# A change to a kernel

A Trainium2 kernel in Tile. Each change is traced through the code before it is run; then its result is given, and at the end why.

## The inputs

From the reference program:

~~~python
D_MODEL = 1024
BATCH = 1
SEQ = 512
DEPTH = 1
CONF_DIM = D_MODEL
CONF_KERNEL = 31
SSM_EXPAND = 2
SSM_INNER = SSM_EXPAND * D_MODEL
SSM_HEAD_DIM = 64
SSM_HEADS = SSM_INNER // SSM_HEAD_DIM
SSM_GROUPS = 4
SSM_STATE = 128
SSM_CONV = 5
SSM_CHUNK = 128
SSM_CONV_CH = SSM_INNER + 2 * SSM_GROUPS * SSM_STATE
IN_SPLITS = (2 * CONF_DIM, SSM_INNER, SSM_INNER, SSM_GROUPS * SSM_STATE,
             SSM_GROUPS * SSM_STATE, SSM_HEADS, SSM_HEADS, D_MODEL, D_MODEL)
IN_COLS = sum(IN_SPLITS)
N_EXPERTS = 32
TOP_K = 4
D_FF = D_MODEL
SWIGLU_ALPHA = 1.702
SWIGLU_LIMIT = 7.0
MOE_BLOCK = 128
EPS = 1e-6
kernel_name = "hybrid_conformer_ssd_moe_encoder"
~~~

The reference program's inputs, by name, type and shape:

~~~text
x: float32 [1, 512, 1024]
c: float32 [1, 1024]
ada_w: float32 [1, 1024, 6144]
ada_b: float32 [1, 6144]
norm_mix_g: float32 [1, 1024]
w_in: float32 [1, 1024, 9280]
conf_dw_w: float32 [1, 31, 1024]
conf_dw_b: float32 [1, 1024]
conf_ln_g: float32 [1, 1024]
conf_ln_b: float32 [1, 1024]
conf_out_w: float32 [1, 1024, 1024]
conf_out_b: float32 [1, 1024]
ssm_conv_w: float32 [1, 5, 3072]
ssm_conv_b: float32 [1, 3072]
dt_bias_f: float32 [1, 32]
dt_bias_b: float32 [1, 32]
a_log_f: float32 [1, 32]
a_log_b: float32 [1, 32]
ssm_d: float32 [1, 32]
ssm_norm_g: float32 [1, 2048]
ssm_out_w: float32 [1, 2048, 1024]
w_o: float32 [1, 1024, 1024]
norm_ffn_g: float32 [1, 1024]
router_w: float32 [1, 1024, 32]
router_b: float32 [1, 32]
w_gu: float32 [1, 32, 1024, 2048]
b_gu: float32 [1, 32, 2048]
w_down: float32 [1, 32, 1024, 1024]
b_down: float32 [1, 32, 1024]
final_ada_w: float32 [1024, 2048]
final_ada_b: float32 [2048]
final_norm_g: float32 [1024]
~~~

## The kernel

This version passes the check below. Parts that the changes do not touch are left out, as marked.

~~~python
import math
from contextlib import ExitStack
import concourse.bass as bass
import concourse.tile as tile
from concourse import mybir
from concourse._compat import with_exitstack
F32 = mybir.dt.float32
F32R = mybir.dt.float32r
BF16 = mybir.dt.bfloat16
I32 = mybir.dt.int32
U32 = mybir.dt.uint32
AF = mybir.ActivationFunctionType
ALU = mybir.AluOpType
PSUM = bass.MemoryType.PSUM
DRAM = bass.MemoryType.DRAM
P = 128
T = 512
NT = T // P
D = 1024
KT = D // P
HEADS = 32
HD = 64
NG = 4
HG = HEADS // NG
CONF_K = 31
SSM_K = 5
NE = 32
TOPK = 4
DFF = 1024
EPS = 1e-6
ALPHA = 1.702
LIMIT = 7.0
C_CONF_A, C_CONF_G, C_Z, C_XS, C_B, C_C, C_DT, C_GC, C_GS = (
    0, 1024, 2048, 4096, 6144, 6656, 7168, 7232, 8256)
@with_exitstack
def encoder_layer_kernel(ctx: ExitStack, tc: tile.TileContext, a, out):
    nc = tc.nc
    V, S, G, PE = nc.vector, nc.scalar, nc.gpsimd, nc.tensor
    const = ctx.enter_context(tc.tile_pool(name="const", bufs=1))
    dram = ctx.enter_context(tc.tile_pool(name="dram", bufs=1, space=DRAM))
    def rows_to_all(ap):
        n = ap.shape[-1]
        return bass.AP(tensor=ap.tensor, offset=ap.offset, ap=[[0, P], [1, n]])
    ones = const.tile([P, P], F32, name="ones")
    V.memset(ones, 1.0)
    ident = const.tile([P, P], F32, name="ident")
    upper = const.tile([P, P], F32, name="upper")
    lower = const.tile([P, P], F32, name="lower")
# ... lines 49 to 53 left out
    mhalf = const.tile([P, NT], F32, name="mhalf")
    V.memset(mhalf, -0.5)
    sel = const.tile([2 * HEADS, HEADS], F32R, name="sel")
    V.tensor_add(sel, ident[:2 * HEADS, :HEADS], ident[:2 * HEADS, HEADS:2 * HEADS])
    selw = const.tile([P, HEADS], F32, name="selw")
# ... lines 59 to 62 left out
    dconst = dense.enter_context(tc.tile_pool(name="dconst", bufs=1))
    onesd = dconst.tile([P, P], F32, name="onesd")
    V.memset(onesd, 1.0 / D)
    ps = dense.enter_context(tc.tile_pool(name="ps", bufs=1, space=PSUM, reuse_waits="tile"))
    wp = dense.enter_context(tc.tile_pool(name="wp", bufs=1, reuse_waits="tile"))
    sb = dense.enter_context(tc.tile_pool(name="sb", bufs=1, reuse_waits="tile"))
    sb1 = dense.enter_context(tc.tile_pool(name="sb1", bufs=1, reuse_waits="tile"))
    sb0 = start.enter_context(tc.tile_pool(name="sb0", bufs=1, reuse_waits="tile", side="right"))
    def bank(tag, name, shape=(P, T)):
        bufs = {"mm": 3, "arg": 1, "cv": 1, "ss": 3}[tag]
        return ps.tile(list(shape), F32, tag=tag, bufs=bufs, name=name)
    NWRAW, NWS = 2, 3
    nsplit = [0]
    def wload(src, dims, name):
        raw = wp.tile([P] + dims, F32, tag="raw", bufs=NWRAW, name=name + "_raw")
        nc.sync.dma_start(raw, src)
        return raw, dims, name
    def wsplit(loaded):
        raw, dims, name = loaded
        hi = wp.tile([P] + dims, F32R, tag="hi", bufs=NWS, name=name + "_hi")
        lo = wp.tile([P] + dims, F32R, tag="lo", bufs=NWS, name=name + "_lo")
        S.copy(hi, raw)
        nsplit[0] += 1
        (G if nsplit[0] % 2 == 0 else V).tensor_sub(lo, raw, hi.bitcast(F32))
        return hi, lo
    w_in = a["w_in"][0].rearrange("(k p) n -> p k n", p=P)
    w_so = a["ssm_out_w"][0].rearrange("(j k p) n -> p j k n", p=P, k=KT)
    w_co = a["conf_out_w"][0].rearrange("(k p) n -> p k n", p=P)
    def group_tiles(g):
        return ([("B", g), ("C", g)] + [("X", 4 * g + j) for j in range(4)] + [("Z", 4 * g + j) for j in range(4)])
    NTAPS, SSD_END, TAP0, NADA, ADA0, ADA1, ADA2, NSSD, SPLIT, SSD0, DTP = (
        5, 4, 0, (3, 1, 2), 5, 18, 50, 1.8, (6, 6, 4), 3, 2)
    conf_tiles = [(t, i) for i in range(KT) for t in ("a", "g")]
    def weave(x, y):
        out_, x, y = [], list(x), list(y)
        while x or y:
            if x:
                out_.append(x.pop(0))
            if y:
                out_.append(y.pop(0))
        return out_
# ... lines 104 to 107 left out
        tiles = group_tiles(g)
# ... lines 109 to 113 left out
    def src_of(t):
        kind, i = t
        if kind == "co":
            return w_co[:, :, i * P:(i + 1) * P], [KT, P]
        if kind in ("so", "sp"):
            return w_so[:, 0 if kind == "so" else 1, :, i * P:(i + 1) * P], [KT, P]
        if kind == "dt":
            return w_in[:, :, C_DT:C_DT + 2 * HEADS], [KT, 2 * HEADS]
        c0 = {"a": C_CONF_A, "g": C_CONF_G, "X": C_XS, "Z": C_Z, "B": C_B, "C": C_C, "gc": C_GC, "gs": C_GS}[kind]
        return w_in[:, :, c0 + i * P:c0 + (i + 1) * P], [KT, P]
    loaded, parts, halves, ypart, hpart = {}, {}, {}, {}, {}
    def do_load(n):
        if n < len(seq) and n not in loaded and n not in parts:
            src, dims = src_of(seq[n])
            loaded[n] = wload(src, dims, f"w{seq[n][0]}{seq[n][1]}")
    def do_split(n):
        if n < len(seq) and n not in parts:
            parts[n] = wsplit(loaded.pop(n))
    cin = sb0.tile([KT, P], F32, name="cin")
    nc.sync.dma_start(cin, a["c"][0].rearrange("(k p) -> k p", p=P))
    xt = sb0.tile([P, NT, D], F32, name="xt")
    ada_w, ada_b = a["ada_w"][0], a["ada_b"][0]
    prm0 = sb0.tile([3 * KT, P], F32, name="prm0")
    nc.scalar.dma_start(prm0[0:KT, :], a["norm_mix_g"][0].rearrange("(k p) -> k p", p=P))
    nc.scalar.dma_start(prm0[KT:, :], ada_b[0:2 * D].rearrange("(k p) -> k p", p=P))
    for tt in range(NT):
        nc.sync.dma_start(xt[:, tt, :], a["x"][0, tt * P:(tt + 1) * P, :])
    araws = {}
    for q in range(2):
        for h in range(2):
            for k in range(KT):
                raw = sb0.tile([P, T], F32, tag="araw", bufs=8, name=f"ada{q}{h}_{k}")
# ... lines 146 to 150 left out
    cact = sb0.tile([KT, P], F32, name="cact")
    S.activation(cact, cin, AF.Tanh, scale=0.5)
    V.scalar_tensor_tensor(cact, cact, 1.0, cin, ALU.add, ALU.mult)
    V.tensor_scalar(cact, cact, 0.5, None, ALU.mult)
# ... lines 155 to 157 left out
    cT = const.tile([P, KT], F32, name="cT")
    V.tensor_copy(cT, pc[:, :KT])
    pm0 = dconst.tile([P, 3 * KT], F32, name="pm0")
    V.tensor_copy(pm0, pc[:, 32:56])
    V.tensor_scalar(pm0[:, 2 * KT:], pm0[:, 2 * KT:], 1.0, None, ALU.add)
    ssq = sb0.tile([P, NT], F32, name="ssq")
    rstd = sb0.tile([P, NT], F32, name="rstd")
    junk = sb0.tile([P, D], F32, name="junk")
    for tt in range(NT):
        S.activation(junk, xt[:, tt, :], AF.Square, accum_out=ssq[:, tt:tt + 1])
    S.activation(rstd, ssq, AF.Copy, bias=EPS, scale=1.0 / D)
    G.tensor_tensor(rstd, rstd, mhalf, ALU.pow)
    for tt in range(NT):
        S.activation(xt[:, tt, :], xt[:, tt, :], AF.Copy, scale=rstd[:, tt:tt + 1])
    xTs = []
    for k in range(KT):
        pt = bank("mm", f"xT{k}")
        for tt in range(NT):
            PE.transpose(pt[:, tt * P:(tt + 1) * P], xt[:, tt, k * P:(k + 1) * P], ident)
        xT = sb0.tile([P, T], F32, name=f"xTs{k}")
# ... lines 178 to 181 left out
    uh = [sb.tile([P, T], F32R, tag="U", bufs=16, name=f"uh{k}") for k in range(KT)]
    ul = [sb.tile([P, T], F32R, tag="U", bufs=16, name=f"ul{k}") for k in range(KT)]
    KH = KT // 2
    def u_half(q):
        accs = [sb0.tile([P, T], F32, tag="acc", bufs=4, name=f"acc{q}{h}") for h in range(2)]
# ... lines 187 to 194 left out
        sh1 = const.tile([P, KH], F32, name=f"sh1{q}")
        sg1 = const.tile([P, KH], F32, name=f"sg1{q}")
# ... lines 197 to 199 left out
        for j in range(KH):
            k = q * KH + j
            xT = xTs[k]
            S.activation(uh[k], xT, AF.Identity, scale=sg1[:, j:j + 1], bias=sh1[:, j:j + 1])
            V.tensor_scalar(xT, xT, sg1[:, j:j + 1], sh1[:, j:j + 1], ALU.mult, ALU.add)
            last = V.tensor_sub(ul[k], xT, uh[k].bitcast(F32))
        return last
    def product_part(n, ks, pt):
        t = seq[n]
        hi, lo = parts[n]
        if t[0] == "dt":
            pt = pt[:2 * HEADS]
        for k in ks:
            rh, rl = (hpart[k] if t[0] == "co" else ypart[k] if t[0] == "so" else ypart[KT + k] if t[0] == "sp"
                      else (uh[k], ul[k]))
            PE.matmul(pt, hi[:, k, :], rh, start=(k == 0 and t[0] != "sp"), stop=False)
            PE.matmul(pt, hi[:, k, :], rl, start=False, stop=False)
            PE.matmul(pt, lo[:, k, :], rh, start=False, stop=(k == KT - 1 and t[0] != "so"))
        return pt
# ... lines 219 to 226 left out
    prm1 = sb0.tile([NP1, D], F32, name="prm1")
# ... lines 228 to 230 left out
    prm2 = sb0.tile([6, 3072], F32, name="prm2")
    nc.gpsimd.dma_start(prm2[0:5, :], a["ssm_conv_w"][0])
    nc.gpsimd.dma_start(prm2[5:6, :], a["ssm_conv_b"][0][None, :])
    prm3 = sb0.tile([16, P], F32, name="prm3")
    nc.gpsimd.dma_start(prm3, a["ssm_norm_g"][0].rearrange("(k p) -> k p", p=P))
    dtb = dconst.tile([P, 2, HEADS], F32, name="dtb")
    alog = dconst.tile([P, 2, HEADS], F32, name="alog")
    drow = dconst.tile([P, HEADS], F32, name="drow")
# ... lines 239 to 243 left out
    c2 = dconst.tile([P, 24, 6], F32, name="c2")
# ... lines 245 to 248 left out
    ssm_ng = dconst.tile([P, 16], F32, name="ssm_ng")
    S.copy(ssm_ng, pp[:, 160:176])
    pp = bank("ss", "pp1")
    c1 = dconst.tile([P, KT, NP1], F32, name="c1")
# ... lines 253 to 259 left out
    sbs = mixer.enter_context(tc.tile_pool(name="sbs", bufs=1, reuse_waits="tile", side="right"))
    shared = {"th", "HC", "m1", "lnsum", "lnmu", "araw", "adacc"}
    HCB, DMB = 8, 3
    def w512(tag, bufs, name, dt_=F32):
        return (sb1 if tag in shared else sbs).tile([P, T], dt_, tag=tag, bufs=bufs, name=name)
    def small(name, tag=None):
        return sbs.tile([P, NT, 2, HEADS], F32, tag=tag or name, bufs=2 if tag else 1, name=name)
    def bc4(t):
        return t[:, None].to_broadcast([P, NT, 2, HEADS])
    aneg = sbs.tile([P, 2, HEADS], F32, name="aneg")
    dt, dta, cdec, eA, wst, ddt = (small(n) for n in ("dt", "dta", "cdec", "eA", "wst", "ddt"))
    rsrc = [sbs.tile([64, T], F32, name=f"rsrc{d}") for d in range(2)]
    rcol = [sbs.tile([P, T], F32R, name=f"rcol{d}") for d in range(2)]
    rrow = [[sbs.tile([P, 4, P], F32R, name=f"rrow{j}{d}") for d in range(2)] for j in range(2)]
# ... lines 274 to 325 left out
    def conv5(ps_in, ct):
        acc = w512("cv5", 2, f"v{ct}")
        S.activation(acc, ps_in, AF.Identity, scale=c2[:, ct, 2:3], bias=c2[:, ct, 5:6])
        for k in (0, 1, 3, 4):
            s = k - SSM_K // 2
            lo_, hi_ = max(0, -s), T - max(0, s)
            V.scalar_tensor_tensor(acc[:, lo_:hi_], ps_in[:, lo_ + s:hi_ + s], c2[:, ct, k:k + 1],
                                   acc[:, lo_:hi_], ALU.mult, ALU.add)
        return acc
    def silu2(dst, half):
        t = w512("th", 2, "th")
        S.activation(t, half, AF.Tanh)
        V.scalar_tensor_tensor(dst, t, 1.0, half, ALU.add, ALU.mult)
    def transposes(src, name):
        pt = bank("mm", name)
        for c in range(NT):
            PE.transpose(pt[:, c * P:(c + 1) * P], src[:, c * P:(c + 1) * P], ident)
        return pt, pt.rearrange("p (c n) -> p c n", c=NT)
    grp, gates, merged, tl = {}, {}, [], {}
    hcs, m1s = {}, {}
    m1_d = dram.tile([KT, P, T], F32, name="m1_d")
    gs_d = dram.tile([KT, P, T], F32, name="gs_d")
    ysT_d = dram.tile([16, P, T], F32, name="ysT_d")
    def group(g):
        if g not in grp:
            grp[g] = dict(
                bT=w512("bT", 2, f"bT{g}"), cT=w512("cT", 2, f"cT{g}"),
                btm=sbs.tile([P, NT, P], F32, tag="btm", bufs=2, name=f"btm{g}"),
                x=sbs.tile([P, NT, T], F32, tag="XZ", bufs=3, name=f"xtm{g}"))
        return grp[g]
    def post(t, pt):
# ... lines 357 to 382 left out
        elif kind == "Z":
# ... lines 384 to 387 left out
            if j == 0:
                g["z"] = sbs.tile([P, NT, T], F32, tag="XZ", bufs=3, name=f"z{i // 4}")
            pt2, v = transposes(zc, f"zt{i}")
            th = w512("th", 2, "th")
            S.activation(th, pt2, AF.Tanh, scale=0.5)
            V.scalar_tensor_tensor(g["z"][:, :, j * P:(j + 1) * P], th.rearrange("p (c n) -> p c n", c=NT), 1.0, v,
                                   ALU.add, ALU.mult)
        elif kind == "a":
# ... lines 396 to 398 left out
        elif kind == "g":
            th = w512("th", 2, "th")
            S.activation(th, pt, AF.Tanh, scale=0.5)
            V.scalar_tensor_tensor(hcs[i], th, 1.0, hcs[i], ALU.add, ALU.mult)
            conv_ready.append(i)
        elif kind == "gc":
            sg = w512("th", 2, f"sgc{i}")
            S.activation(sg, pt, AF.Tanh, scale=0.5)
            nc.sync.dma_start(m1_d[i], sg)
        elif kind == "gs":
            sg = w512("th", 2, f"sgs{i}")
            S.activation(sg, pt, AF.Tanh, scale=0.5)
            nc.sync.dma_start(gs_d[i], sg)
        elif kind == "sp":
# ... lines 413 to 415 left out
        elif kind == "co":
# ... lines 417 to 421 left out
            h_, l_ = (tl["mg"].tile([P, T], F32R, tag="Y", bufs=16, name=f"m{j}{i}") for j in "hl")
# ... lines 423 to 426 left out
    def head8(t, c, d, h0):
        return t[:, c, d, h0:h0 + HG, None].to_broadcast([P, HG, HD])
    def v8(t):
        return t.rearrange("p (h e) -> p h e", h=HG)
    def ssd(g):
# ... lines 432 to 434 left out
        H = {}
        todo = [(0, 0), (1, 3), (0, 1), (1, 2), (0, 2), (1, 1)]
        prev = {0: None, 1: None}
        def weighted(d, c):
            xw = w512("xw", 2, f"xw{g}{d}{c}")
            G.tensor_mul(v8(xw), v8(xtm[:, c, :]), head8(wst, c, d, h0))
            return xw
# ... lines 442 to 462 left out
        def args(c, half):
            cs = slice(c * P, (c + 1) * P)
            ex = w512("ex", 2, f"ex{g}{c}{half}")
            for d in (0, 1):
                pg = bank("arg", f"arg{g}{c}{half}{d}")
                rr = rrow[half][d]
                for i in range(4):
                    hh = h0 + 4 * half + i
                    S.activation(rr[0:64, i, :], rsrc[d][:, cs], AF.Copy, scale=selw[0:64, hh:hh + 1])
                PE.matmul(pg, rcol[d][:, cs], rr.rearrange("p h i -> p (h i)"), start=True, stop=True)
                if d == 0:
# ... lines 474 to 477 left out
            dm = sbs.tile([P, 4, P], F32, tag="dm", bufs=DMB, name=f"dm{g}{c}{half}")
            for i in range(4):
                hh = h0 + 4 * half + i
                S.activation(dm[:, i, :], upper, AF.Identity, scale=ddt[:, c, 0, hh:hh + 1],
                             bias=dt[:, c, 1, hh:hh + 1])
            dmf = dm.rearrange("p h i -> p (h i)")
            G.tensor_mul(dmf, dmf, ex)
            return dm
        def begin(c):
            cs = slice(c * P, (c + 1) * P)
            pcb = bank("ss", f"cb{g}{c}")
            PE.matmul(pcb[:, :P], bT[:, cs], cTt[:, cs], start=True, stop=True)
            cb = sbs.tile([P, P], F32, tag="cb", bufs=2, name=f"cb{g}{c}")
            S.copy(cb, pcb[:, :P])
            cbd = sbs.tile([P, 1], F32, tag="cbd", bufs=2, name=f"cbd{g}{c}")
            cbj = sbs.tile([P, P], F32, tag="cbj", bufs=1, name=f"cbj{g}{c}")
            V.scalar_tensor_tensor(cbj, cb, 1.0, ident, ALU.mult, ALU.mult, accum_out=cbd)
            deff = sbs.tile([P, HG], F32, tag="deff", bufs=2, name=f"deff{g}{c}")
            V.scalar_tensor_tensor(deff, dt[:, c, 1, h0:h0 + HG], cbd, drow[:, h0:h0 + HG], ALU.mult, ALU.add)
            return cb, deff
        def carried(c, deff):
            acc = w512("yacc", 2, f"yacc{g}{c}")
            G.tensor_mul(v8(acc), v8(xtm[:, c, :]), deff[:, :, None].to_broadcast([P, HG, HD]))
            cs = slice(c * P, (c + 1) * P)
            for d in (0, 1):
                if (d, c) in H:
                    po = bank("ss", f"po{g}{c}{d}")
                    PE.matmul(po, cTt[:, cs], H[d, c], start=True, stop=True)
                    t1 = w512("t1", 2, f"t1{g}{c}{d}")
                    V.tensor_mul(v8(t1), v8(po), head8(eA, c, d, h0))
                    G.tensor_add(acc, acc, t1)
            return acc
        def masked(dm, cb):
            G.tensor_mul(dm, dm, cb[:, None, :].to_broadcast([P, 4, P]))
        def product(c, half, dm, py):
            for i in range(4):
                h = 4 * half + i
                PE.matmul(py[:, h * HD:(h + 1) * HD], dm[:, i, :], xtm[:, c, h * HD:(h + 1) * HD],
                          start=True, stop=True)
        def gated(c, acc, py):
            z = q["z"]
            V.tensor_add(acc, acc, py)
            V.tensor_mul(acc, acc, z[:, c, :])
            sq = sbs.tile([P, 1], F32, tag="sq", bufs=2, name=f"sq{g}{c}")
            yj = w512("t1", 2, f"yj{g}{c}")
            S.activation(yj, acc, AF.Square, accum_out=sq)
            S.activation(sq, sq, AF.Copy, bias=4 * EPS, scale=1.0 / T)
            G.tensor_tensor(sq, sq, mhalf[:, 0:1], ALU.pow)
            S.activation(acc, acc, AF.Copy, scale=sq)
        def out_(c, acc):
            cs = slice(c * P, (c + 1) * P)
            pt = bank("ss", f"yT{g}{c}")
            for j in range(4):
                PE.transpose(pt[:, j * P:(j + 1) * P], acc[:, j * P:(j + 1) * P], ident)
            yT = w512("yT", 1, f"yT{g}{c}")
            S.copy(yT, pt)
            nc.sync.dma_start(ysT_d[4 * g:4 * g + 4, :, cs].rearrange("k p t -> p k t"),
                              yT.rearrange("p (k t) -> p k t", k=4))
# ... lines 536 to 556 left out
    def conv31():
        m = CONF_K // 2
        for i in range(KT):
# ... lines 560 to 563 left out
            acc = hcs[i]
            S.activation(acc, h, AF.Identity, scale=c1[:, i, m:m + 1], bias=c1[:, i, 31:32])
            for k in range(CONF_K):
                s = k - m
# ... lines 568 to 574 left out
    def conf_norm():
# ... lines 576 to 602 left out
        for tt in range(NT):
            PE.matmul(pv[:, tt:tt + 1], sq_[:, tt * P:(tt + 1) * P], onesd[:, 0:1], start=True, stop=True)
        rs4 = sb1.tile([P, NT], F32, name="lnrs4")
        S.activation(rs4, pv[:, :NT], AF.Copy, bias=EPS)
        G.tensor_tensor(rs4, rs4, mhalf, ALU.pow)
        yield False
        pb = bank("ss", "lnrs")
        for tt in range(NT):
# ... lines 611 to 617 left out
        for i in range(KT):
            t = hcs[i]
            V.tensor_mul(t, t, rs)
            S.activation(t, t, AF.Identity, scale=c1[:, i, 32:33], bias=c1[:, i, 33:34])
            silu2(t, t)
            x1_, x2_ = (tl["hp"].tile([P, T], F32R, name=f"ht{j}{i}") for j in "hl")
# ... lines 624 to 627 left out
    ada_d = dram.tile([48, P], F32, name="ada_d")
    adac = sb1.tile([P, 48], F32, name="adac")
# ... lines 630 to 632 left out
        def columns(i, h, acc):
            pt = bank("ss", f"ada{i}{h}")
            for j in range(4):
                PE.matmul(pt[:, j:j + 1], acc[:, j * P:(j + 1) * P], ones[:, 0:1], start=True, stop=True)
            V.tensor_copy(adac[:, 8 * i + 4 * h:8 * i + 4 * h + 4], pt[:, 0:4])
# ... lines 638 to 674 left out
    def y_parts(k):
        yr = w512("araw", 3, f"yr{k}")
        nc.sync.dma_start(yr, ysT_d[k])
        if k < KT:
            h_, l_ = (tl["mg"].tile([P, T], F32R, tag="Y", bufs=16, name=f"y{j}{k}") for j in "hl")
        else:
            h_, l_ = (sb.tile([P, T], F32R, tag="U", bufs=16, name=f"y{j}{k}") for j in "hl")
        S.activation(h_, yr, AF.Copy, scale=ssm_ng[:, k:k + 1])
        V.scalar_tensor_tensor(l_, yr, ssm_ng[:, k:k + 1], h_.bitcast(F32), ALU.mult, ALU.subtract)
        ypart[k] = (h_, l_)
    def product_of(n):
        t = seq[n]
        if n in early:
            return product_part(n, range(KH, KT), early.pop(n))
        if t[0] == "sp":
            pt = halves.pop(t[1])
        else:
            pt = bank("mm", f"p{t[0]}{t[1]}")
        if t[0] == "so":
            halves[t[1]] = pt
        return product_part(n, range(KT), pt)
    def open_tail():
        tl["g2"] = tl["keep"].tile([P, D], F32, name="row_g2")
        tl["sc"] = sc = tl_stack.enter_context(tc.tile_pool(name="tlc", bufs=1, reuse_waits="tile", side="right"))
        for nm in ("g1", "gv", "sh2"):
            tl[nm] = sc.tile([P, D], F32, name="row_" + nm)
        for nm, i in (("g1", 0), ("sh2", 1), ("gv", 2), ("g2", 3)):
            nc.sync.dma_start(tl[nm], rows_to_all(ada_d[8 * i:8 * i + 8, :].rearrange("a b -> (a b)")))
        g_ = sc.tile([P, D], F32, tag="vtm", bufs=2, name="g_")
        nc.sync.dma_start(g_, rows_to_all(a["norm_ffn_g"][0]))
        V.scalar_tensor_tensor(tl["gv"], tl["gv"], 1.0, g_, ALU.add, ALU.mult)
        V.tensor_scalar(tl["g1"], tl["g1"], 0.5, None, ALU.mult)
    def open_router():
        sc = tl["sc"]
        rw = sc.tile([P, KT, NE], F32, name="rw")
        nc.sync.dma_start(rw, a["router_w"][0].rearrange("(k p) e -> p k e", p=P))
        rb = sc.tile([P, NE], F32, name="rb")
        nc.sync.dma_start(rb, rows_to_all(a["router_b"][0]))
        rr_ = sc.tile([3 * KT, P], F32, tag="rr", bufs=1, name="rrows")
# ... lines 714 to 717 left out
        rc = sc.tile([P, 3, KT], F32, name="rc")
# ... lines 719 to 728 left out
    WOE = 2
    def load_wo():
        k = len(wo_load)
        raw = wr.tile([P, D], F32, tag="wraw", bufs=3, name=f"wraw{k}")
        wo_load.append((nc.sync.dma_start(raw, a["w_o"][0, k * P:(k + 1) * P, :]), raw))
    def split_wo():
        k = len(wo)
        raw = wo_load[k][1]
        hi = (wr if k < WOE else wl).tile([P, D], F32R, name=f"woh{k}")
        lo = (wr if k < WOE else wl).tile([P, D], F32R, name=f"wol{k}")
        S.copy(hi, raw)
        V.tensor_sub(lo, raw, hi.bitcast(F32))
        wo.append((hi, lo))
# ... lines 742 to 746 left out
    slot = 0
    n = 0
    credit = [0.0, 0.0, 0.0]
    def background(ntaps, nssd, nada=2):
        nonlocal conv_live
        for p_ in list(posts):
            if next(p_, "end") == "end":
                posts.remove(p_)
        for j, rate in enumerate((nssd, nada, ntaps)):
            credit[j] += rate
        if not ssds:
            credit[0] = 0.0
        while credit[0] >= 1.0 and ssds:
            credit[0] -= 1.0
            if next(ssds[0], "end") == "end":
                ssds.pop(0)
        while credit[1] >= 1.0:
            credit[1] -= 1.0
            if next(ada, "end") in ("end", False):
                credit[1] = 0.0
        while credit[2] >= 1.0 and conv_live:
            credit[2] -= 1.0
            r = next(conv, "end")
            if r == "end":
                conv_live = False
            if r is not True:
                credit[2] = 0.0
    def ada_rate(n):
        if "keep" in tl:
            return NADA[2] if "taps" in tl else 0
        return NADA[0] if ADA0 < n < ADA1 else NADA[1] if n > ADA2 else 0
    while n < len(seq):
        t = seq[n]
        if t == ("gs", SSD_END):
            while ssds:
                background(NTAPS if n >= TAP0 else 0, 3)
            while posts:
                background(NTAPS if n >= TAP0 else 0, 2)
            mixer.close()
            tl["keep"] = ctx.enter_context(tc.tile_pool(name="keep", bufs=1, reuse_waits="tile", side="right"))
            tl["mg"] = tl_mg.enter_context(tc.tile_pool(name="mg", bufs=1, reuse_waits="tile", side="right"))
            wr = tl_mg.enter_context(tc.tile_pool(name="wr", bufs=1, reuse_waits="tile", side="right"))
            tl["hp"] = tl_hp.enter_context(tc.tile_pool(name="hp", bufs=1, reuse_waits="tile", side="right"))
# ... lines 790 to 799 left out
        if t[0] == "co":
            gates[t[1]] = (w512("m1", 2, f"rm{t[1]}"), w512("th", 2, f"rg{t[1]}"))
            nc.sync.dma_start(gates[t[1]][0], m1_d[t[1]])
            nc.sync.dma_start(gates[t[1]][1], gs_d[t[1]])
        if t[0] == "sp":
            gates[t[1]] = w512("th", 2, f"rg{t[1]}")
            nc.sync.dma_start(gates[t[1]], gs_d[t[1]])
        do_load(n + 3)
# ... lines 808 to 828 left out
    NRAW, NEARLY, NHL, HK = 7, 6, 4, 2
    NS, ND, NSMALL, NOVR = 2, 2, 16, 24
    NB, HB, FIXED = NE + ND, P // 2, 100
    NLARGE = NE - NS - NSMALL
# ... lines 833 to 835 left out
    ovr = keep.tile([1, 2 * NOVR + 2], I32, name="ovr")
    osel = keep.tile([2 * NE, NOVR], F32R, name="osel")
    selb = keep.tile([2 * NE, NB], F32R, name="selb")
    expb = keep.tile([1, NB], I32, name="expb")
    w_0 = keep.tile([P, NS], F32, name="w_0")
    toks_0 = keep.tile([P, NS], I32, name="toks_0")
    w_b = keep.tile([P, NB], F32, name="w_b")
    toks_b = keep.tile([P, NB], I32, name="toks_b")
    iota_e = keep.tile([P, NE], F32, name="iota_e")
    moe = ExitStack()
    mw = moe.enter_context(tc.tile_pool(name="mw", bufs=1, reuse_waits="tile"))
    scp = moe.enter_context(tc.tile_pool(name="scp", bufs=1, reuse_waits="tile"))
    tlps, tlw = ExitStack(), ExitStack()
    ps = tlps.enter_context(tc.tile_pool(name="tlps", bufs=1, space=PSUM, reuse_waits="tile"))
    wl = tlw.enter_context(tc.tile_pool(name="wl", bufs=1, reuse_waits="tile"))
    def ob(name):
        return ps.tile([P, T], F32, tag="o", bufs=3, name=name)
    def wa_(name):
        return ps.tile([P, T], F32, tag="wa", bufs=4, name=name)
    def wo_product(tt, n, ks, pt):
        ts_, cs = slice(tt * P, (tt + 1) * P), slice(n * T, (n + 1) * T)
        for k in ks:
            l, r = [m[:, ts_] for m in merged[k]], wo[k]
            PE.matmul(pt, l[0], r[0][:, cs], start=(k == 0), stop=False)
            PE.matmul(pt, l[1], r[0][:, cs], start=False, stop=False)
            PE.matmul(pt, l[0], r[1][:, cs], start=False, stop=(k == KT - 1))
    def load_x(tt):
        x1.append(x1p.tile([P, D], F32, tag="x1", bufs=X1B, name=f"x1_{tt}"))
        nc.sync.dma_start(x1[tt], a["x"][0, tt * P:(tt + 1) * P, :])
    X1B = 2
    x1 = []
    was = [[wa_(f"wa{tt}{n}") for n in range(2)] for tt in range(2)]
    tl_hp.close()
# ... lines 869 to 873 left out
    x1p = tl_stack.enter_context(tc.tile_pool(name="x1p", bufs=1, reuse_waits="tile", side="right"))
    su = scp.tile([P, P], BF16, name="su")
    sub_ = scp.tile([P, P], F32, name="sub_")
    V.tensor_sub(sub_, upper, ident)
    V.tensor_copy(su, sub_)
    ones_b = scp.tile([P, P], BF16, name="ones_b")
    V.memset(ones_b, 1.0)
    G.iota(iota_e, pattern=[[1, NE]], base=0, channel_multiplier=0, allow_small_or_imprecise_dtypes=True)
    zero_c = scp.tile([P, 1], F32, name="zero_c")
    V.memset(zero_c, 0.0)
    iota_r = scp.tile([P, P], F32, name="iota_r")
    G.iota(iota_r, pattern=[[1, P]], base=0, channel_multiplier=0, allow_small_or_imprecise_dtypes=True)
    rpos = scp.tile([P, NB], F32, name="rpos")
    def put(places_, first):
        places_ = list(places_)
        step = places_[1] - places_[0] if len(places_) > 1 else 1
        G.iota(rpos[:, places_[0]:places_[-1] + 1:step], pattern=[[1, len(places_)]], base=first, channel_multiplier=0,
               allow_small_or_imprecise_dtypes=True)
# ... lines 892 to 900 left out
    NONE = 2 * T
    tok = scp.tile([P, NT], I32, name="tok")
    G.iota(tok, pattern=[[P, NT]], base=0, channel_multiplier=1)
    tokm = scp.tile([P, NT], F32, name="tokm")
    V.tensor_copy(tokm, tok)
    V.tensor_scalar(tokm, tokm, float(-NONE), None, ALU.add)
    tab_d = dram.tile([(T + HB) * NE, 2], I32, name="tab_d")
    v_d = dram.tile([T, D], F32, name="v_d")
    y_d = dram.tile([T, D], F32, name="y_d")
    for k in range(KT):
        if len(wo_load) < KT:
            load_wo()
        if len(wo) < KT:
            split_wo()
        for tt in range(2):
            for n in range(2):
                wo_product(tt, n, [k], was[tt][n])
        if k in (3, 5, 7):
            load_x(len(x1))
    open_router()
    ohb, ents, dests = [], [], []
    pslot = ps.tile([P, T], F32, tag="slot", bufs=1, name="pslot")
    zero_b = scp.tile([P, P], BF16, name="zero_b")
# ... lines 924 to 926 left out
    def chain(tt):
        ts_ = slice(tt * P, (tt + 1) * P)
        def st(name, n, dt_=F32, bufs=2):
            return (scp if bufs == NT else sc).tile([P] + (n if isinstance(n, list) else [n]), dt_, tag=name, bufs=bufs,
                                                    name=f"{name}{tt}")
        vT = st("vT", [KT, P], bufs=1)
        v = sc.tile([P, D], F32, tag="vtm", bufs=2, name=f"v{tt}")
        sq, sq2 = st("vsq", 1), st("vsq2", 2)
        def half(n, pt):
            cs = slice(n * T, (n + 1) * T)
            V.tensor_mul(pt, pt, tl["g1"][:, cs])
            V.tensor_add(x1[tt][:, cs], x1[tt][:, cs], pt)
            pt = ob(f"vT{tt}{n}")
            for k in range(4):
                PE.transpose(pt[:, k * P:(k + 1) * P], x1[tt][:, (4 * n + k) * P:(4 * n + k + 1) * P], ident)
            cp = S.copy(vT[:, 4 * n:4 * n + 4, :], pt.rearrange("p (k t) -> p k t", k=4))
            with tc.issue_after(cp.ins):
                S.activation(v[:, cs], x1[tt][:, cs], AF.Square, accum_out=sq2[:, n:n + 1])
        if tt < 2:
            yield
# ... lines 947 to 954 left out
            yield
            half(1, pts[1])
        pl = ob(f"lg{tt}")
        for k in range(KT):
            PE.matmul(pl[:, :NE], vT[:, k, :], tl["rw"][:, k, :], start=(k == 0), stop=(k == KT - 1))
        V.tensor_add(sq, sq2[:, 0:1], sq2[:, 1:2])
        S.activation(sq, sq, AF.Copy, bias=EPS, scale=1.0 / D)
        G.tensor_tensor(sq, sq, mhalf[:, 0:1], ALU.pow)
        nc.sync.dma_start(y_d[ts_, :], x1[tt])
        c0, c1_ = slice(0, T), slice(T, D)
        S.activation(v[:, c0], x1[tt][:, c0], AF.Copy, scale=sq)
        G.tensor_mul(v[:, c0], v[:, c0], tl["gv"][:, c0])
        G.tensor_add(v[:, c0], v[:, c0], tl["sh2"][:, c0])
        V.scalar_tensor_tensor(v[:, c1_], x1[tt][:, c1_], sq, tl["gv"][:, c1_], ALU.mult, ALU.mult)
        V.tensor_add(v[:, c1_], v[:, c1_], tl["sh2"][:, c1_])
        vs.append(v)
        if tt < NT - 1:
            nc.sync.dma_start(v_d[ts_, :], v)
        yield
        lg, mx, ix, ixf = st("lg", NE), st("mx", 8), st("ix", 8, U32), st("ixf", TOPK)
        V.scalar_tensor_tensor(lg, pl[:, :NE], sq, tl["rb"], ALU.mult, ALU.add)
        V.max(out=mx, in_=lg)
        V.max_index(out=ix, in_max=mx, in_values=lg)
# ... lines 978 to 1003 left out
        V.tensor_reduce(out=rk, in_=oh, axis=mybir.AxisListType.X, op=ALU.add)
# ... lines 1005 to 1028 left out
    def go_on(tt, n):
        for _ in range(n):
            next(chains[tt])
# ... lines 1032 to 1044 left out
    def places():
        H = 2 * NE
        pplace = ps.tile([P, 2, T], F32, tag="dn", bufs=1, name="pplace")
        def pbk(name):
            return pplace[:, 1, :]
        work = ms.tile([P, D], F32, tag="hh", bufs=2, name="pwork")
        used = [360]
        def t1(name, n=1, rows_=H):
            used[0] += n
            return work[:rows_, used[0] - n:used[0]]
# ... lines 1055 to 1075 left out
        V.tensor_reduce(out=rank, in_=gt[:, NS:], axis=mybir.AxisListType.X, op=ALU.add)
# ... lines 1077 to 1086 left out
        for s_ in slots:
            pst = pbk("pst")
            PE.transpose(pst[:H, 0:P], s_, ident)
            t_ = ms.tile([H, P], F32, tag="hl", bufs=2, name=f"slotsT{len(sT)}")
# ... lines 1091 to 1101 left out
        su64 = ms.tile([H, 2, NE], F32, tag="hh", bufs=2, name="su64")
# ... lines 1103 to 1112 left out
        V.tensor_reduce(out=nb, in_=fl, axis=mybir.AxisListType.X, op=ALU.add)
# ... lines 1114 to 1141 left out
    def scatter_table():
        fill = ms.tile([P, (T + HB) * NE // P, 2], I32, tag="hy", bufs=3, name="fill")
# ... lines 1144 to 1147 left out
        for tt in range(NT):
# ... lines 1149 to 1155 left out
    ovr_d = dram.tile([2, NOVR], I32, name="ovr_d")
# ... lines 1157 to 1159 left out
    def rows(b):
        return slice(0, HB if b in small else P)
    def expert(s):
        if s not in regs:
            regs[s] = nc.sync.value_load(expb[0:1, s:s + 1], min_val=0, max_val=NE - 1)
        return regs[s]
    def weights_of(s):
        if s < NS:
            return a["w_gu"][0, s], a["w_down"][0, s]
        e_ = expert(s)
        return (a["w_gu"][0][bass.ds(e_, 1)].rearrange("o p n -> (o p) n"),
                a["w_down"][0][bass.ds(e_, 1)].rearrange("o p n -> (o p) n"))
# ... lines 1172 to 1180 left out
    def m_load(n, dma=nc.sync):
# ... lines 1182 to 1186 left out
        raw = (mw if j < NEARLY else mw2).tile([P, 2 * DFF], F32, tag=f"raw{j}", bufs=1, name=f"mr{n}")
# ... lines 1188 to 1204 left out
    with tc.issue_after(wo_load[-1][0].ins):
        for n in range(NEARLY):
            m_load(n)
    ms = mw2 = None
    slot = {}
    def m_split(n):
        if n >= len(chunks):
            return
        raw = raws.pop(n)
        hi = mh.tile([P, 2 * DFF], F32R, tag="hi", bufs=NHL, name=f"mh{n}")
        lo = mh.tile([P, 2 * DFF], F32R, tag="lo", bufs=NHL, name=f"ml{n}")
        S.copy(hi, raw)
        V.tensor_sub(lo, raw, hi.bitcast(F32))
        hls[n] = (hi, lo)
    order = [b for st_ in steps for b in st_]
    def gather_block(b, w_, tok_, sel_):
        if b in order:
            x_ = xg[order.index(b) % 2]
        else:
            x_ = ms.tile([P, D], F32, tag="sg", bufs=1, name="xo")
            V.memset(x_, 0.0)
        r = rows(b)
        x_ = x_[r]
        gathered.append(nc.gpsimd.indirect_dma_start(
            out=x_, out_offset=None, in_=v_d, in_offset=bass.IndirectOffsetOnAxis(ap=tok_[r], axis=0),
            bounds_check=T - 1, oob_is_err=False))
        slot[b] = dict(w=w_[r], tok=tok_[r], sel=sel_, x=x_)
    def gather(s):
        if s >= NE:
            return
        for b in steps[s]:
            if b < NS:
                gather_block(b, w_0[:, b:b + 1], toks_0[:, b:b + 1], sel[:, b:b + 1])
            else:
                gather_block(b, w_b[:, b:b + 1], toks_b[:, b:b + 1], selb[:, b:b + 1])
    def two_parts(src, name, b, scale=None):
        n = HB if b in small else P
        pt = ps.tile([P, KT, P], F32, tag="tr", bufs=1, name="tr" + name)[:, :, :n]
        for k in range(KT):
            PE.transpose(pt[:, k, :], src[:, k * P:(k + 1) * P], ident[:n, :n])
        both = ms.tile([P, KT, P], F32R, tag=name + "h", bufs=2, name=name + "h")
        if b in small:
            hi, lo = both[:, :, :n], both[:, :, n:]
        else:
            hi, lo = both, ms.tile([P, KT, P], F32R, tag=name + "l", bufs=2, name=name + "l")
        if scale is None:
            S.copy(hi, pt)
            V.tensor_sub(lo, pt, hi.bitcast(F32))
        else:
            S.activation(hi, pt, AF.Copy, scale=scale)
            V.scalar_tensor_tensor(lo, pt, scale, hi.bitcast(F32), ALU.mult, ALU.subtract)
        return both if b in small else hi, lo
    def x_parts(s):
        if s < NE:
            for b in steps[s]:
                if b in small:
                    slot[b]["fold"] = f_ = folds[small_at.index(b) % 2 if b < NE else 2]
                    G.tensor_copy(f_[:HB, :HB], selb[:, b:b + 1].bitcast(F32).to_broadcast([H2, HB]))
                slot[b]["xT"] = two_parts(slot[b]["x"], "x", b)
    SILU_LIMIT = ALPHA * LIMIT / (1.0 + math.exp(-ALPHA * LIMIT))
    def act(b, gate, up, c0, n):
        q, r = slot[b], rows(b)
        if "h" not in q:
            q["h"] = ms.tile([P, DFF], F32, tag="hy", bufs=3, name=f"h{b}")[r]
        sg = ms.tile([P, DFF], F32, tag="sg", bufs=1, name=f"sg{b}")[r, c0:c0 + n]
        h = q["h"][:, c0:c0 + n]
        S.activation(sg, gate[r], AF.Silu, scale=ALPHA)
        V.tensor_scalar(h, up[r], LIMIT + 1.0, 1.0 - LIMIT, ALU.min, ALU.max)
        V.scalar_tensor_tensor(h, sg, SILU_LIMIT, h, ALU.min, ALU.mult)
    def h_parts(blocks):
        for b in blocks:
            slot[b]["hT"] = two_parts(slot[b].pop("h"), "h", b, 1.0 / ALPHA)
    def leave(b, cols, pd):
        q, r = slot[b], rows(b)
        if "y" not in q:
            q["y"] = ms.tile([P, D], F32, tag="hy", bufs=3, name=f"y{b}")[r]
        V.scalar_tensor_tensor(q["y"][:, cols], pd[r], q["w"], tl["g2"][r, cols], ALU.mult, ALU.mult)
    def scatter(b):
        q = slot.pop(b)
        nc.gpsimd.indirect_dma_start(out=y_d, out_offset=bass.IndirectOffsetOnAxis(ap=q["tok"], axis=0),
                                     in_=q["y"], in_offset=None, bounds_check=T - 1, oob_is_err=False,
                                     compute_op=ALU.add)
    def bias(pt, b, tab, cols):
        PE.matmul(pt, slot[b]["sel"].to_broadcast([2 * NE, P]), tab[:2 * NE, cols], start=False, stop=True)
    def three3(pt, l, r, k, w, cols, first):
        PE.matmul(pt, l[:, k, :], w[0][:, cols], start=first, stop=False)
        PE.matmul(pt, r[:, k, :], w[0][:, cols], start=False, stop=False)
        PE.matmul(pt, l[:, k, :], w[1][:, cols], start=False, stop=False)
    def two2(pt, l, k, w, cols, first):
        PE.matmul(pt, l[:, k, :], w[0][:, cols], start=first, stop=False)
        PE.matmul(pt, l[:, k, :], w[1][:, cols], start=False, stop=(k == KT - 1))
    def lower(pt, tab):
        S.copy(tab[HB:], pt[HB:])
    def folded(pt, b, tab):
        PE.matmul(pt, slot[b]["fold"], tab, start=False, stop=True, skip_group_check=True)
    def banks(tag, b):
        return ps.tile([P, 2, T], F32, tag=tag, bufs=1, name=f"{tag}_{b}")
    def flat(pt):
        return pt.rearrange("p j n -> p (j n)")
    def parts(b, src, k, pt, w, cols, first):
        if b in small:
            two2(pt, slot[b][src][0], k, w, cols, first)
        else:
            three3(pt, *slot[b][src], k, w, cols, first)
    pend, late = {}, []
    def act_small(b, gate, up, cols):
        for (pt, c0, n), at in zip(((gate, 0, D), (up, D, D)) if cols is None else
                                   ((gate, cols.start, T), (up, D + cols.start, T)), range(2)):
            for j in range(n // T):
                folded(pt[:, j * T:(j + 1) * T], b, bgu[:, c0 + j * T:c0 + (j + 1) * T])
        act(b, gate, up, 0 if cols is None else cols.start, D if cols is None else T)
    def out_small(b, pt, cols, last):
        for c0 in range(cols.start, cols.stop, T):
            folded(pt[:, c0 - cols.start:c0 - cols.start + T], b, bdn[:, c0:c0 + T])
            leave(b, slice(c0, c0 + T), pt[:, c0 - cols.start:c0 - cols.start + T])
        if last:
            scatter(b)
    def m_product(n, kind, blocks, k):
# ... lines 1323 to 1340 left out
        elif kind == "gu":
# ... lines 1342 to 1349 left out
            if kp == 3:
                cols = slice(n_ * T, (n_ + 1) * T)
                (g1_, u1_), (g2_, u2_) = ([x[:, h, :] for h in range(2)] for x in pend["gu"])
                for h, pt in enumerate((g1_, u1_)):
                    bias(pt, b, bgu, slice(h * D + n_ * T, h * D + (n_ + 1) * T))
                act(b, g1_, u1_, n_ * T, T)
                for h, pt in enumerate((g2_, u2_)):
                    lower(pt, bgu[:, h * D + n_ * T:h * D + (n_ + 1) * T])
                late.append(lambda: act_small(blocks[1], g2_, u2_, cols))
        elif len(blocks) == 1:
            if k == 0:
# ... lines 1361 to 1392 left out
    mw2 = moe.enter_context(tc.tile_pool(name="mw2", bufs=1, reuse_waits="tile"))
    xgp = moe.enter_context(tc.tile_pool(name="xgp", bufs=1, reuse_waits="tile"))
    xg = [xgp.tile([P, D], F32, name=f"xg{j}") for j in range(2)]
# ... lines 1396 to 1405 left out
    mh = moe.enter_context(tc.tile_pool(name="mh", bufs=1, reuse_waits="tile"))
    ms = moe.enter_context(tc.tile_pool(name="ms", bufs=1, reuse_waits="tile"))
    slots12 = ms.tile([P, 4 * NE], F32, name="slots12")
    S.copy(slots12, pslot[:, 0:4 * NE])
    slots = [slots12[:, 0:2 * NE], slots12[:, 2 * NE:]]
    tlps.close()
    ps = moe.enter_context(tc.tile_pool(name="mps", bufs=1, space=PSUM, reuse_waits="tile"))
# ... lines 1413 to 1420 left out
    bgu = ms.tile([P, 2 * DFF], F32R, name="bgu")
    bdn = ms.tile([P, D], F32R, name="bdn")
    folds = [ms.tile([P, P], F32R, name=f"fold{j}") for j in range(3)]
# ... lines 1424 to 1427 left out
    for b_, src, more in ((bgu[:H2, 0:D], a["b_gu"][0][:, 0:D], 0.0), (bgu[:H2, D:], a["b_gu"][0][:, D:], 1.0),
                          (bdn[:H2], a["b_down"][0], 0.0)):
        raw = ms.tile([H2, D], F32, tag="hy", bufs=3, name="braw")
# ... lines 1431 to 1433 left out
    def bias_table(b_, raw, more):
        if more:
            V.tensor_scalar(raw, raw, more, None, ALU.add)
        S.copy(b_, raw)
        V.tensor_sub(b_[NE:], raw[NE:], b_[NE:].bitcast(F32))
    def final_rows():
        for x_, nm, i in zip(xg, ("shf", "gf"), (4, 5)):
            tl[nm] = x_
            nc.sync.dma_start(x_, rows_to_all(ada_d[8 * i:8 * i + 8, :].rearrange("a b -> (a b)")))
        tl["g_"] = ms.tile([P, D], F32, tag="hy", bufs=3, name="gfin")
        nc.sync.dma_start(tl["g_"], rows_to_all(a["final_norm_g"]))
    for n, (kind, s, k) in enumerate(chunks):
        if n:
            m_load(n + NRAW - 1)
        if n == len(chunks) - 4:
            with tc.issue_after(last_load[0].ins):
                final_rows()
        m_split(n + NHL - 1)
# ... lines 1452 to 1472 left out
    with tc.For_i(0, n_rest, 1) as b:
        er = ms.tile([1, 2], I32, tag="er", bufs=1, name="er")
# ... lines 1475 to 1477 left out
        os_ = ms.tile([2 * NE, 1], F32R, tag="os", bufs=1, name="os_")
        V.tensor_copy(os_, osel[:, bass.ds(b, 1)])
        t_ = ms.tile([P, 2], I32, tag="otab", bufs=1, name="otab")
# ... lines 1481 to 1492 left out
        for n in range(base, len(chunks)):
            if n > base:
                m_load(n + NRAW - 1)
            m_split(n + NHL - 1)
            m_product(n, chunks[n][0], [NB], chunks[n][2])
            if n == base + KT - 1:
                h_parts([NB])
    fin = []
    for tt in range(NT):
        f12 = mw.tile([P, 2, D], F32, tag=f"raw{tt}", bufs=1, name=f"fin{tt}")
        f1, f2 = f12[:, 0, :], f12[:, 1, :]
        nc.sync.dma_start(f1, y_d[tt * P:(tt + 1) * P, :])
        sq = ms.tile([P, 1], F32, name=f"fsq{tt}")
        S.activation(f2, f1, AF.Square, accum_out=sq)
        S.activation(sq, sq, AF.Copy, bias=EPS, scale=1.0 / D)
        G.tensor_tensor(sq, sq, mhalf[:, 0:1], ALU.pow)
        V.scalar_tensor_tensor(f2, f1, sq, tl["gf"], ALU.mult, ALU.mult)
        fin.append(f2)
    for tt in range(NT):
        for n in range(2):
            cs = slice(n * T, (n + 1) * T)
            (G if tt == 0 else V).tensor_add(fin[tt][:, cs], fin[tt][:, cs], tl["shf"][:, cs])
        nc.sync.dma_start(out[0, tt * P:(tt + 1) * P, :], fin[tt])
    moe.close()
_INS = ['x', 'c', 'ada_w', 'ada_b', 'norm_mix_g', 'w_in', 'conf_dw_w', 'conf_dw_b', 'conf_ln_g', 'conf_ln_b', 'conf_out_w', 'conf_out_b', 'ssm_conv_w', 'ssm_conv_b', 'dt_bias_f', 'dt_bias_b', 'a_log_f', 'a_log_b', 'ssm_d', 'ssm_norm_g', 'ssm_out_w', 'w_o', 'norm_ffn_g', 'router_w', 'router_b', 'w_gu', 'b_gu', 'w_down', 'b_down', 'final_ada_w', 'final_ada_b', 'final_norm_g']
_OUTS = [((1, 512, 1024), 'float32')]
def kernel(**inputs):
# ... lines 1520 to 1526 left out
    for name in _INS:
# ... lines 1528 to 1531 left out
        args.append(nc.dram_tensor(f"in_{name}_dram", a.shape, _mybir.dt.from_np(a.dtype), kind="ExternalInput").ap())
    for i, (shape, dtype) in enumerate(_OUTS):
        dt = _mybir.dt.from_np(_np.dtype(dtype))
        args.append(nc.dram_tensor(f"out_{i}_dram", shape, dt, kind="ExternalOutput").ap())
# ... lines 1536 to 1541 left out
~~~

## The check

Each version is built for the chip and then run in the instruction-level simulator with its race detector on. The run must end, and the outputs must be finite and agree with the reference within bounds. A version can fail by a data race, a semaphore race, a deadlock, NaN or inf, wrong values, a read of memory that it has not written, or a refusal by the build. The simulator fills memory that was never written with NaN and refuses most reads of bytes that still belong to an earlier tile. Tile gives a tile its slot at its first write; tiles of one tag take their slots in the order in which the code first writes them, while other ready work may be reordered; a deadlock over slots is found when the kernel is built.

## Change 1, to the kernel above

~~~diff
--- before.py
+++ after.py
@@ -92,6 +92,7 @@
         return ([("B", g), ("C", g)] + [("X", 4 * g + j) for j in range(4)] + [("Z", 4 * g + j) for j in range(4)])
     NTAPS, SSD_END, TAP0, NADA, ADA0, ADA1, ADA2, NSSD, SPLIT, SSD0, DTP = (
         5, 4, 0, (3, 1, 2), 5, 18, 50, 1.8, (6, 6, 4), 3, 2)
+    ZERO_Y = 24
     conf_tiles = [(t, i) for i in range(KT) for t in ("a", "g")]
     def weave(x, y):
         out_, x, y = [], list(x), list(y)
@@ -344,6 +345,8 @@
     grp, gates, merged, tl = {}, {}, [], {}
     hcs, m1s = {}, {}
     m1_d = dram.tile([KT, P, T], F32, name="m1_d")
+    x1_d = dram.tile([T, D], F32, name="x1_d")
+    y_d = dram.tile([T, D], F32, name="y_d")
     gs_d = dram.tile([KT, P, T], F32, name="gs_d")
     ysT_d = dram.tile([16, P, T], F32, name="ysT_d")
     def group(g):
@@ -777,6 +780,12 @@
         return NADA[0] if ADA0 < n < ADA1 else NADA[1] if n > ADA2 else 0
     while n < len(seq):
         t = seq[n]
+        if n == ZERO_Y:
+            zy = w512("th", 2, "zy")
+            V.memset(zy, 0.0)
+            for tt in range(NT):
+                for h in range(2):
+                    nc.sync.dma_start(y_d[tt * P:(tt + 1) * P, h * T:(h + 1) * T], zy)
         if t == ("gs", SSD_END):
             while ssds:
                 background(NTAPS if n >= TAP0 else 0, 3)
@@ -906,7 +915,6 @@
     V.tensor_scalar(tokm, tokm, float(-NONE), None, ALU.add)
     tab_d = dram.tile([(T + HB) * NE, 2], I32, name="tab_d")
     v_d = dram.tile([T, D], F32, name="v_d")
-    y_d = dram.tile([T, D], F32, name="y_d")
     for k in range(KT):
         if len(wo_load) < KT:
             load_wo()
@@ -960,7 +968,7 @@
         V.tensor_add(sq, sq2[:, 0:1], sq2[:, 1:2])
         S.activation(sq, sq, AF.Copy, bias=EPS, scale=1.0 / D)
         G.tensor_tensor(sq, sq, mhalf[:, 0:1], ALU.pow)
-        nc.sync.dma_start(y_d[ts_, :], x1[tt])
+        nc.sync.dma_start(x1_d[ts_, :], x1[tt])
         c0, c1_ = slice(0, T), slice(T, D)
         S.activation(v[:, c0], x1[tt][:, c0], AF.Copy, scale=sq)
         G.tensor_mul(v[:, c0], v[:, c0], tl["gv"][:, c0])
@@ -1278,7 +1286,7 @@
         q, r = slot[b], rows(b)
         if "y" not in q:
             q["y"] = ms.tile([P, D], F32, tag="hy", bufs=3, name=f"y{b}")[r]
-        V.scalar_tensor_tensor(q["y"][:, cols], pd[r], q["w"], tl["g2"][r, cols], ALU.mult, ALU.mult)
+        S.activation(q["y"][:, cols], pd[r], AF.Copy, scale=q["w"])
     def scatter(b):
         q = slot.pop(b)
         nc.gpsimd.indirect_dma_start(out=y_d, out_offset=bass.IndirectOffsetOnAxis(ap=q["tok"], axis=0),
@@ -1440,6 +1448,9 @@
         for x_, nm, i in zip(xg, ("shf", "gf"), (4, 5)):
             tl[nm] = x_
             nc.sync.dma_start(x_, rows_to_all(ada_d[8 * i:8 * i + 8, :].rearrange("a b -> (a b)")))
+        for j in range(2):
+            tl["x1", j] = (mw2 if j else mw).tile([P, 2, D], F32, tag=f"raw{6 * j}", bufs=1, name=f"x1f{j}")
+            nc.sync.dma_start(tl["x1", j], x1_d[2 * j * P:2 * (j + 1) * P, :].rearrange("(t p) n -> p t n", p=P))
         tl["g_"] = ms.tile([P, D], F32, tag="hy", bufs=3, name="gfin")
         nc.sync.dma_start(tl["g_"], rows_to_all(a["final_norm_g"]))
     for n, (kind, s, k) in enumerate(chunks):
@@ -1499,9 +1510,11 @@
                 h_parts([NB])
     fin = []
     for tt in range(NT):
-        f12 = mw.tile([P, 2, D], F32, tag=f"raw{tt}", bufs=1, name=f"fin{tt}")
+        f12 = mw.tile([P, 2, D], F32, tag=f"raw{tt + 1}", bufs=1, name=f"fin{tt}")
         f1, f2 = f12[:, 0, :], f12[:, 1, :]
         nc.sync.dma_start(f1, y_d[tt * P:(tt + 1) * P, :])
+        V.tensor_mul(f1, f1, tl["g2"])
+        V.tensor_add(f1, f1, tl["x1", tt // 2][:, tt % 2, :])
         sq = ms.tile([P, 1], F32, name=f"fsq{tt}")
         S.activation(f2, f1, AF.Square, accum_out=sq)
         S.activation(sq, sq, AF.Copy, bias=EPS, scale=1.0 / D)
~~~

### Trace

1. The diff in order.
 - `ZERO_Y = 24`: a constant.
 - DRAM tiles `x1_d` and `y_d`, both [512, 1024] F32, are now made beside `m1_d`. The later `y_d` line is removed.
 - Main loop, n == 24: tile `zy` [128, 512], tag "th" (2 buffers, pool `sb1`), a Vector memset, and eight sync DMAs into `y_d`.
 - `chain`: x1 is stored to `x1_d` instead of `y_d`.
 - `leave`: the Vector op with `q["w"]` and `g2` becomes a ScalarE Copy with scale `q["w"]`.
 - `final_rows`: two tiles [128, 2, 1024], tags "raw0" (pool `mw`) and "raw6" (pool `mw2`), are loaded from `x1_d`.
 - Ending: `fin` tiles move from raw0..raw3 to raw1..raw4. `f1` is multiplied by `tl["g2"]`, then x1 is added.

2. Does the zero fill cover `y_d`? tt=0,h=0 writes rows 0..127, columns 0..511; tt=1,h=1 writes rows 128..255, columns 512..1023; tt=3,h=1 writes rows 384..511, columns 512..1023. That is eight blocks of 128×512 = 524288 elements, exactly 512×1024. The source shape [128, 512] matches. The memset precedes the DMAs through a tracked dependency on `zy`.

3. Is tag "th" safe at n=24? `w512` sends "th" to `sb1` because it is in `shared`. `zy` is read only by the eight DMAs, all written in the same block. A later "th" tile that takes `zy`'s slot waits for those DMAs, and for data they wait only for the memset. No later instruction is needed to release it, and n=24 lies within the main loop. This slot use makes no cycle.

4. Do accumulating scatters meet the zero fill in order? `scatter` names `out=y_d` with `compute_op=ALU.add`. The Trainium skill's DMA page warns that nothing holds the bytes between an accumulate's read and its write, so a semaphore wait is required. Both accesses go through the tile `y_d`, whose history Tile tracks, and the write and read-modify-write overlap. The waits that went with the old x1 store now go with the zero stores. The final read `nc.sync.dma_start(f1, y_d[...])` follows the scatters by the same tracking.

5. Arithmetic: before, x1 + Σ(pd·w·g2). Now Σ(pd·w), then `V.tensor_mul(f1, f1, tl["g2"])` and the add of x1. `g2` is a row repeated over all partitions and depends only on the column, so it factors out of the sum over experts. The values agree up to fp32 rounding. Rows padded by out-of-range tokens are still dropped by `bounds_check=T - 1, oob_is_err=False`.

6. Is the new `leave` legal? ScalarE may read PSUM and write SBUF; the scale is a per-partition [r, 1] F32 operand, from `w_0` or `w_b` for the blocks of `gather`. `pd[r]` and `q["y"][:, cols]` have the shapes that the Vector form used with `g2[r, cols]`. A ScalarE read beside matmuls of other banks is legal, and same-bank pairs are ordered by Tile. Some callers are in left-out parts of `m_product`; the function's own operands stand as printed.

7. Does x1 come back with the right rows? j=0 loads rows 0..255, j=1 rows 256..511, with "(t p) n -> p t n". For tt=0: `tl["x1", 0][:, 0, :]`, rows 0..127. For tt=3: `tl["x1", 1][:, 1, :]`, rows 384..511. `x1_d` is written for all four tt in `chain`. The tile is 2×1024×4 = 8192 bytes, equal to a raw [P, 2048] F32 tile, so no slot grows. `g2` is in pool "keep", opened on `ctx`, and is still alive.

8. What happens to raw0 and raw6 after `final_rows`? It is called at `n == len(chunks) - 4`. There `m_load(n + NRAW - 1)` has index len+2, beyond the list in that loop, so no ordinary load follows. A raw0 tile still awaiting its split releases through that split, which needs nothing from x1f0. For the main loop the two slots are obtainable.

9. What lies between the load of x1f0/x1f1 and their last read? The reads are in `for tt in range(NT)` after `with tc.For_i(0, n_rest, 1) as b:`. That loop's body runs `for n in range(base, len(chunks))` with `m_load(n + NRAW - 1)` for n > base. `m_load` makes `(mw if j < NEARLY else mw2).tile(..., tag=f"raw{j}", bufs=1)`. So the overflow block allocates from the raw tags again, while x1f0 and x1f1 are live.

10. Which j does the overflow block use? The line that sets j is left out. `h_parts([NB])` at n == base + KT - 1 marks 8 gate/up chunks; w_down is 1024×1024, which at 2048 values per partition per chunk gives 4 more, 12 in all. The printed stride is 7: for n = base+1 the load is base+7, for n = base+5 it is base+11, so base..base+6 are loaded earlier, in left-out lines. NRAW=7 and `j < NEARLY` with NEARLY=6 give tags 0..6. Twelve consecutive chunks rotating over seven tags touch every tag, raw0 and raw6 included, wherever base falls. Only a special case in the left-out lines could spare them, and the diff adds none.

11. Follow raw0, bufs=1. x1f0's release depends on all its accessors, the last being `V.tensor_add(f1, f1, tl["x1", 0][:, 1, :])` at tt=1, after the loop. The overflow load first writes a new raw0 tile and needs x1f0 released. f1 itself reads `y_d`, which the loop's scatter writes, so the add comes after the loop. So the load waits for the add, the add for the loop, and the loop for the load. raw6 closes the same way through x1f1 at tt=2 and 3. The cycle is static: n_rest = 0 at run time does not remove it from the schedule.

12. Do other tiles living across the loop show the same pattern? `shf` and `gf` occupy `xg`, and `gather_block` for a block outside `order` takes tag "sg" instead, leaving `xg` alone. The old `fin` tiles on raw0..raw3 were first written after the loop. The new `fin` on raw1..raw4 also start after it and wait only for loop tiles. Only x1f0 and x1f1 span it on tags the body reuses.

13. Weighing: zero fill, factoring, indices, scatter order and operands hold. The one fault is the slot cycle of steps 9 to 11, certain on every schedule if j rotates over seven tags as the printed constants indicate, and met at build before any value is computed. The remaining doubt is the unseen line for j. The forecast is a deadlock over slots raw0 and raw6.

Verdict before the run: it deadlocks (chance of passing: 20 in 100).

### Result

The version deadlocked.

~~~text
DeadlockException: Deadlock detected!
Tile mr384_16104 (needed by I-16063, BassTileLoopBlock from kernel.py::1484) is waiting for a slot of tag 'raw6' of pool 'mw2' (bufs=1); all of that tag's slots are held by x1f1_15920.
If the tiles on a line above must be live at the same time, raise bufs= for their tag or give some of them another tag.
  line 1549, in kernel: with _tile.TileContext(nc) as tc:
~~~

## Trying a fix

Step 11 found this fault: the message's holder `x1f1_15920` is its raw6 case, and waiting `mr384_16104` is chunk 384 of the overflow loop, `I-16063`; 384 leaves remainder 6 by `NRAW` = 7. Both x1 tiles need loading after the loop, since raw0 is likely next (385).

~~~diff
--- before.py
+++ after.py
@@ -1449,7 +1449,4 @@
             tl[nm] = x_
             nc.sync.dma_start(x_, rows_to_all(ada_d[8 * i:8 * i + 8, :].rearrange("a b -> (a b)")))
-        for j in range(2):
-            tl["x1", j] = (mw2 if j else mw).tile([P, 2, D], F32, tag=f"raw{6 * j}", bufs=1, name=f"x1f{j}")
-            nc.sync.dma_start(tl["x1", j], x1_d[2 * j * P:2 * (j + 1) * P, :].rearrange("(t p) n -> p t n", p=P))
         tl["g_"] = ms.tile([P, D], F32, tag="hy", bufs=3, name="gfin")
         nc.sync.dma_start(tl["g_"], rows_to_all(a["final_norm_g"]))
@@ -1509,4 +1506,7 @@
             if n == base + KT - 1:
                 h_parts([NB])
+    for j in range(2):
+        tl["x1", j] = (mw2 if j else mw).tile([P, 2, D], F32, tag=f"raw{6 * j}", bufs=1, name=f"x1f{j}")
+        nc.sync.dma_start(tl["x1", j], x1_d[2 * j * P:2 * (j + 1) * P, :].rearrange("(t p) n -> p t n", p=P))
     fin = []
     for tt in range(NT):
~~~

First written after the loop, x1f0 and x1f1 wait only for chunks that the loop has finished with, as the `fin` tiles do on raw1 to raw4. No tile is added or grown, and both pools stay open until `moe.close()`. The remaining risk is a second fault that the build error hid: the earlier zero fill, the ScalarE `leave`, or a left-out line. The printed operands and shapes show none. Chance of passing: 87 in 100.

The patched version passed the check.

The pass confirms that the slot cycle was the only fault the check met. The patch cures it, and the patched version was not run on a chip. The cycle over `raw0` rests on the left-out line that sets j, and no run tested that half alone. Loading after the loop is not the only cure, as "need" in the try suggests: the x1 loads could also stay ahead of the loop on a tag of their own, where SBUF has room, which no run here tested.

## Why change 1 failed

The rule: in Tile a tile's release depends on all its accessors, so it holds its slot until the last of them. As the message's advice implies, one slot cannot serve two tiles that must be live together. Before the change the tiles on raw tags beyond the loop were the `fin` tiles, first written behind it, so none spanned it.

On a chip. The build stops while the instructions are being ordered, so no program exists and nothing reaches a chip.

The trace in hindsight. The forecast was right. Steps 9 to 11 decided it. The message confirms the `raw6` half; it does not name `raw0`, so that half remains likely only. Recounted: eight zero blocks make 524288 elements; a [P, 2, D] tile has 8192 bytes per partition; base+7 and base+11 follow from `NRAW` = 7. Step 10 rested on left-out lines: the line setting j, and the count of 12 chunks, which was inferred. The result settles that the loop does ask for `raw6`. The zero fill, the factoring of `g2`, the x1 indices and the ScalarE form of `leave` are supported by the pass of the patched version, which leaves them unchanged.

To carry over. When a tile is first written ahead of a `For_i` block and last used after it, count its slot as taken for the whole loop, and check that the `bufs` of its tag leave the loop body the slots that it needs, those taken by prefetch helpers such as `m_load` included.
